# A change to a kernel

A Trainium2 kernel in Tile. Each change is traced through the code before it is run; then its result is given, and at the end why.

## The inputs

From the reference program:

~~~python
D_MODEL = 1024
BATCH = 1
SEQ = 512
DEPTH = 2
CHUNK = 64
SGU_GROUPS = 4
SGU_GROUP_DIM = 64
SGU_WIDTH = SGU_GROUPS * SGU_GROUP_DIM
SGU_BLOCK = 128
RET_HEADS = 4
RET_KDIM = 64
RET_VDIM = 64
POOL_WINDOWS = (2, 4, 8, 16)
POOL_GROUP_DIM = 64
POOL_WIDTH = 4 * POOL_GROUP_DIM
MLA_HEADS = 4
MLA_Q_RANK = 256
MLA_KV_RANK = 128
MLA_NOPE_DIM = 64
MLA_ROPE_DIM = 32
MLA_V_DIM = 64
Q_BLOCK = 128
ROPE_BASE = 10000.0
N_BRANCH = 4
BRANCH_WIDTH = 256
D_FF = 2816
PLE_DIM = 256
ALPHA = (2 * DEPTH) ** 0.25
BETA = (8 * DEPTH) ** -0.25
LN_EPS = 1e-5
RMS_EPS = 1e-6
GN_EPS = 1e-5
IN_SIZES = (SGU_WIDTH, SGU_WIDTH,
            RET_HEADS * RET_KDIM, RET_HEADS * RET_KDIM, RET_HEADS * RET_VDIM, RET_HEADS * RET_VDIM,
            POOL_WIDTH,
            MLA_Q_RANK, MLA_KV_RANK, MLA_ROPE_DIM,
            N_BRANCH * D_MODEL)
IN_COLS = sum(IN_SIZES)
kernel_name = 'hybrid_gated_streaming_block'
~~~

The reference program's inputs, by name, type and shape:

~~~text
x: float32 [1, 512, 1024]
p: float32 [2, 1, 512, 256]
positions: int32 [1, 512]
ffn1_up: float32 [2, 1024, 5632]
ffn1_down: float32 [2, 2816, 1024]
ln1_g: float32 [2, 1024]
ln1_b: float32 [2, 1024]
w_in: float32 [2, 1024, 6304]
sgu_ln_g: float32 [2, 256]
sgu_ln_b: float32 [2, 256]
sgu_w: float32 [2, 4, 128, 128]
sgu_b: float32 [2, 4, 128]
pool_w: float32 [2, 4, 64, 64]
pool_scale: float32 [2, 256]
mla_q_norm: float32 [2, 256]
mla_kv_norm: float32 [2, 128]
mla_w_uq: float32 [2, 256, 384]
mla_w_ukv: float32 [2, 128, 512]
w_branch: float32 [2, 4, 256, 1024]
w_out: float32 [2, 1024, 1024]
ln2_g: float32 [2, 1024]
ln2_b: float32 [2, 1024]
ffn2_up: float32 [2, 1024, 5632]
ffn2_down: float32 [2, 2816, 1024]
w_ple_gate: float32 [2, 1024, 1024]
w_ple: float32 [2, 256, 1024]
ln3_g: float32 [2, 1024]
ln3_b: float32 [2, 1024]
~~~

## The kernel

This version passes the check below. Parts that the changes do not touch are left out, as marked.

~~~python
import math
from contextlib import ExitStack
import numpy as np
import concourse.bass as bass
import concourse.tile as tile
from concourse import mybir
F32 = mybir.dt.float32
F32R = mybir.dt.float32r
I32 = mybir.dt.int32
AF = mybir.ActivationFunctionType
ALU = mybir.AluOpType
AX = mybir.AxisListType
PSUM = bass.MemoryType.PSUM
DRAM = bass.MemoryType.DRAM
P = 128
D = 1024
KD = D // P
SEQ = 512
NT = SEQ // P
DEPTH = 2
NFF = 22
ALPHA2 = 2.0 * float(np.float32((2 * DEPTH) ** 0.25))
CHUNKS = ((0, 6), (6, 12), (12, 18), (18, 22))
HT = SEQ // 2
HK = KD // 2
# ... lines 26 to 31 stand in the diff
        self.gen, self.ready, self.done = gen, 0.0, False
class Weave:
    def __init__(self):
        self.now, self.chains, self.depth = 0.0, [], 0
    def tick(self, us):
        self.now += us
        if self.depth == 0:
            for c in list(self.chains):
                if not c.done and c.ready <= self.now:
                    self.step(c)
    def step(self, c):
        self.depth += 1
        try:
            wait = next(c.gen)
            c.ready = self.now + wait
        except StopIteration:
            c.done = True
            self.chains.remove(c)
        self.depth -= 1
    def spawn(self, gen):
        c = Chain(gen)
        self.chains.append(c)
        self.step(c)
        return c
    def need(self, *cs):
        for c in cs:
            while not c.done:
                self.now = max(self.now, c.ready)
                self.step(c)
class Trunk:
    def __init__(self, tc, ctx, t):
# ... lines 63 to 65 left out
        self.ring = pool(name="ring", bufs=1)
        self.small = pool(name="small", bufs=4)
# ... lines 68 to 70 left out
        self.qh, self.ql = [c.tile([P, 7, HK, HT], F32R, tag=q, name=q) for q in ("qh", "ql")]
        self.z = [c.tile([P, D], F32, tag=f"z{i}", name=f"z{i}") for i in range(NT)]
# ... lines 73 to 75 left out
        self.more, self.nslot, self.nstage = None, 0, 0
        self.scratch = [self.dram.tile([P, D], F32, tag=f"xs{i}", name=f"xs{i}") for i in range(NT)]
        self.w = Weave()
    def bank(self, name, shape=None):
        return self.psum.tile(shape or [P, 512], F32, tag="b", name=name)
# ... lines 81 to 83 left out
        return [p.tile([P, 1024], F32R, tag=q, name=q, bufs=n) for q in ("whi", "wlo")]
# ... lines 85 to 87 left out
        return p.tile([P, 1024], F32, tag="stage", name="stage", bufs=n)
    def halves(self, src, n):
        h, lo = self.slot()
        self.split(h[:, :n], lo[:, :n], src[:, :n])
        return h, lo
    def weights(self, src, n=1024):
        s = self.stage()
        self.nc.sync.dma_start(out=s[:, :n], in_=src)
        return self.halves(s, n)
    def mm3(self, ps, lh, ll, rh, rl, start, stop, **more):
        mm = self.nc.tensor.matmul
        mm(ps, lh, rl, start=start, stop=False, **more)
        mm(ps, ll, rh, start=False, stop=False, **more)
        mm(ps, lh, rh, start=False, stop=stop, **more)
        self.w.tick(3 * max(ps.free_size() / 2370.0, 0.105))
    def mm(self, ps, l, r, start, stop):
        self.nc.tensor.matmul(ps, l, r, start=start, stop=stop)
# ... lines 105 to 108 left out
    def split(self, hi, lo, src):
        self.nc.scalar.copy(hi, src)
        self.nc.vector.tensor_tensor(lo, src, hi.bitcast(F32), op=ALU.subtract)
# ... lines 112 to 117 left out
        return self.extra.enter_context(self.tc.tile_pool(name="more", bufs=1, reuse_waits="tile"))
    def rstd(self, var, eps, n, name):
        nc = self.nc
        r = self.small.tile([P, n], F32, tag="rs" + name, name="rs" + name)
# ... lines 122 to 124 left out
    def begin(self, up, fp):
        v = self.nc.vector
        ws = [self.slot() for _ in range(4)]
        raw = [self.stage() for q in range(4)]
        ps = [self.bank("up") for _ in range(4)]
        warm = fp.tile([P, 2, SEQ], F32, tag="cc", name="warm", bufs=3)
        self.nc.vector.memset(warm, 0.0)
        warm = warm[:, 0].bitcast(F32R)
        for _ in range(12):
            self.nc.tensor.matmul(ps[3], warm[:, :P], warm, start=True, stop=True)
        xs = [fp.tile([P, HK, SEQ], F32, tag="h", name=f"x0_{q}", bufs=3) for q in range(2)]
        def part(w, q, k):
            c = 512 * (q // 2) + P * (k % HK)
            return w[2 * (q % 2) + k // HK][:, c:c + P]
        for kk in range(KD // 2):
            x = xs[kk // 2][:, 2 * (kk % 2):2 * (kk % 2) + 2, :]
            def weight(q):
                c = 512 * (q // 2) + 256 * (kk % 2)
                n, c = 2 * (q % 2) + kk // 2, slice(c, c + 256)
                self.nc.sync.dma_start(out=raw[n][:, c], in_=up[0][:, n, c])
                self.split(ws[n][0][:, c], ws[n][1][:, c], raw[n][:, c])
            weight(0)
            for j in range(2):
                k = 2 * kk + j
                self.nc.sync.dma_start(out=x[:, j, :], in_=self.t["xT"][:, k, :])
                sl = (slice(None), slice(0, 4, 3) if k < HK else slice(1, 3), k % HK, slice(None))
                self.split(self.qh[sl], self.ql[sl], x[:, j, :].rearrange("p (c n) -> p c n", c=2))
            for q in range(1, 4):
                weight(q)
        for kk in range(KD // 2):
            for q, p in enumerate(ps):
                for k in (2 * kk, 2 * kk + 1):
                    for c in range(2):
                        h, lo = self.x(k, c)
                        self.mm3(p[:, c * HT:(c + 1) * HT], part([w[0] for w in ws], q, k),
                                 part([w[1] for w in ws], q, k), h, lo, k == 0 and c == 0, k == KD - 1,
                                 skip_group_check=True)
        for j in range(0, HK, 2):
            b = [[xs[r][:, j:j + 2, c * HT:(c + 1) * HT] for c in range(2)] for r in range(2)]
            t = self.sums(2)
            v.tensor_tensor(t[0], b[0][0], b[0][1], op=ALU.subtract)
            self.combine(t, b[0][1], b[1][0], b[1][1])
            for c in range(4):
                self.split(self.qh[:, 3 + c, j:j + 2, :], self.ql[:, 3 + c, j:j + 2, :], t[c])
        return ps
    def sums(self, nk):
        a, b = [self.stage().rearrange("p (c k n) -> p c k n", c=2, k=nk) for _ in range(2)]
        return [a[:, 0], b[:, 0], a[:, 1], b[:, 1]]
    def combine(self, t, b12, b21, b22):
        v = self.nc.vector
        v.tensor_tensor(t[2], b22, b12, op=ALU.subtract)
        v.scalar_tensor_tensor(t[1], t[0], -1.0, b22, op0=ALU.mult, op1=ALU.subtract)
        v.scalar_tensor_tensor(t[3], t[1], -1.0, b21, op0=ALU.mult, op1=ALU.subtract)
    def blocks(self, src, n):
        add = lambda o, x, y: self.nc.vector.tensor_tensor(o[:, :n], x[:, :n], y[:, :n], op=ALU.add)
# ... lines 180 to 183 left out
        early = (yield) or self.more is None
        a11 = get(0)
        yield self.halves(a11, n)
        a12 = get(1)
        yield self.halves(a12, n)
# ... lines 189 to 195 left out
        yield self.halves(a11, n)
        yield self.halves(s1, n)
        yield self.halves(a21, n)
# ... lines 199 to 201 left out
        yield self.halves(a12, n)
        yield self.halves(a22, n)
    def unit(self, src, n, tok, c11, c12, c22, early=False):
        nc = self.nc
        v = nc.vector
        sides, wide = (2, n // 4) if tok else (n // 512, HT)
        bank = lambda q: self.bank(q, [P, sides * wide])
        both = lambda ps: ps.rearrange("p (j n) -> p j n", j=sides)
        ws = self.blocks(src, n)
        next(ws)
        where = {"B11": 0, "B21": 1, "B22": 2, "T1": 3, "T2": 4, "T3": 5, "T4": 6}
        def product(ps, b, first, w):
            q = where[b]
            for j in range(sides):
                if tok and q < 2:
                    self.ready(j)
                for k in range(HK):
                    if tok:
                        s, c = slice(j * P, (j + 1) * P), slice(k * wide, (k + 1) * wide)
                        ops = self.qh[:, q, k, s], self.ql[:, q, k, s], w[0][:, c], w[1][:, c]
                    else:
                        c = slice(j * 512 + k * P, j * 512 + (k + 1) * P)
                        ops = w[0][:, c], w[1][:, c], self.qh[:, q, k, :], self.ql[:, q, k, :]
                    self.mm3(ps[:, j * wide:(j + 1) * wide], *ops, first and j == 0 and k == 0, k == HK - 1,
                             skip_group_check=True)
        X, Z = bank("sX"), bank("sZ")
        self.ready(*(range(NT // 2) if not tok else ()))
        product(X, "B11", True, ws.send(early))
        nc.scalar.copy(c11, both(X))
        product(Z, "B21", True, next(ws))
        v.tensor_tensor(c11, both(Z), c11, op=ALU.add)
        yield
        self.ready(*range(NT))
        Y = bank("sY")
        product(X, "T2", False, next(ws))
        nc.scalar.copy(c12, both(X))
        product(Y, "T1", True, next(ws))
        nc.scalar.copy(c22, both(Y))
        product(X, "T3", False, next(ws))
        v.scalar_tensor_tensor(c22, both(X), -1.0, c22, op0=ALU.mult, op1=ALU.subtract)
        product(Y, "B22", False, next(ws))
        v.tensor_tensor(c12, both(Y), c12, op=ALU.add)
        product(X, "T4", False, next(ws))
        yield both(X)
    def tok_unit(self, src, n, raw, early=False):
# ... lines 247 to 249 left out
        yield
        self.nc.scalar.activation(raw[:, 0:2, w:], next(u), AF.Copy, scale=-1.0)
        yield
# ... lines 253 to 256 left out
    def trig(self, scratch):
# ... lines 258 to 261 left out
        two_pi = 2.0 * math.pi
        def parts(v, n, bits):
            out = []
            for _ in range(n):
                m, e = math.frexp(v)
                q = math.trunc(m * 2 ** bits) / 2 ** bits * 2.0 ** e
                out.append(q)
# ... lines 269 to 276 left out
        if scratch is not None:
# ... lines 278 to 288 left out
            def rnd(k, src, scale):
                v.tensor_scalar(k, src, scale, magic, op0=ALU.mult, op1=ALU.add)
# ... lines 291 to 304 left out
            v.tensor_tensor(s, r, e, op=ALU.subtract)
# ... lines 306 to 308 left out
            v.tensor_tensor(r, r, e, op=ALU.subtract)
# ... lines 310 to 320 left out
            v.tensor_scalar(s, s, -1.0, 0.5 * math.pi, op0=ALU.mult, op1=ALU.add)
# ... lines 322 to 325 left out
    def load_gb(self, gb, l, which):
        self.aside(gb[:, 0, :], self.t[f"ln{which}_g"][l].partition_broadcast(P))
        self.aside(gb[:, 1, :], self.t[f"ln{which}_b"][l].partition_broadcast(P))
    def affine(self, gb, i):
        z, pin = self.z[i], self.tc.keep_in_program_order
        pin(self.nc.vector.tensor_tensor(z, z, gb[:, 0, :], op=ALU.mult))
        pin(self.nc.vector.tensor_tensor(z, z, gb[:, 1, :], op=ALU.add))
    def gains(self, l, which):
        gb = self.small.tile([P, 2, KD], F32, tag="gbT", name="gbT", bufs=2)
        self.aside(gb, self.t["lnT"][l, which - 1])
        return gb
    def stats(self, z, i, half):
        if half == 0:
            self.st[i] = self.small.tile([P, 2, 6], F32, tag="st", name="st", bufs=5)
        self.nc.vector.bn_stats(self.st[i][:, half, :], z[:, half * 512:(half + 1) * 512])
    def norm_last(self, z, i, g, b):
        nc = self.nc
        mv = self.small.tile([P, 2], F32, tag="mv", name="mv")
        nc.vector.bn_aggr(mv, self.st[i])
        r = self.rstd(mv[:, 1:2], 4e-5, 1, "ln")
        cols = [slice(j * 512, (j + 1) * 512) for j in range(2)]
        for c in cols:
            nc.vector.scalar_tensor_tensor(z[:, c], z[:, c], mv[:, 0:1], g[:, c], op0=ALU.subtract, op1=ALU.mult)
        for c in cols:
            nc.vector.scalar_tensor_tensor(z[:, c], z[:, c], r[:, 0:1], b[:, c], op0=ALU.mult, op1=ALU.add)
            nc.sync.dma_start(out=self.t["out"][i][:, c], in_=z[:, c])
# ... lines 352 to 365 stand in the diff
            self.split(part(self.qh, q), part(self.ql, q), src)
        yield 6.5
        for j in range(2):
            ps = self.bank("lnT", [P, 4, P])
# ... lines 370 to 380 stand in the diff
        (h11, l11), (h21, l21), (h22, l22), (h12, l12) = [
            (self.qh[:, q].bitcast(F32), self.ql[:, q].bitcast(F32)) for q in range(4)]
        t1, t2, t3, t4 = t
        def put(q, src):
            self.split(self.qh[:, q], self.ql[:, q], src)
        v.tensor_tensor(t1, h11, h12, op=sub)
        v.tensor_tensor(t1, t1, l12, op=sub)
        v.tensor_tensor(t1, t1, l11, op=add)
        v.scalar_tensor_tensor(t2, t1, -1.0, h22, op0=ALU.mult, op1=sub)
        v.tensor_tensor(t2, t2, l22, op=sub)
        put(4, t2)
        v.tensor_tensor(t3, h22, h12, op=sub)
        v.tensor_tensor(t3, t3, l12, op=sub)
        v.tensor_tensor(t3, t3, l22, op=add)
        put(5, t3)
        v.scalar_tensor_tensor(t4, t2, -1.0, h21, op0=ALU.mult, op1=sub)
# ... lines 397 to 402 stand in the diff
        q = ((0, 3), (1, 2))[k // HK][c]
        return self.qh[:, q, k % HK, :], self.ql[:, q, k % HK, :]
    def tok_proj(self, name, src, n):
        ws = [self.weights(src[pr], 2 * n) for pr in range(4)]
        for i in range(NT):
            self.ready(i)
            s = slice((i % 2) * P, (i % 2 + 1) * P)
            ps = self.bank(name)
            for k in range(KD):
                w, m = ws[k // 2], slice((k % 2) * n, (k % 2 + 1) * n)
                h, lo = self.x(k, i // 2)
                self.mm3(ps[:, :n], h[:, s], lo[:, s], w[0][:, m], w[1][:, m], k == 0, k == KD - 1)
            yield i, ps
    def ready(self, *toks):
        if self.ln:
            self.w.need(*(self.ln[i] for i in toks))
    def ffn(self, l, which, last):
        pool = lambda n: self.tc.tile_pool(name=f"{n}{l}{which}", bufs=1, reuse_waits="tile")
        if which == 2:
            with pool("ple") as pp:
                self.ple(l, self.z, pp)
        with pool("ffn") as fp:
            self.ffn_body(l, which, last, fp, self.z)
    def ffn_body(self, l, which, last, fp, z):
# ... lines 427 to 433 stand in the diff
        def finish(pr, cc, X, nb):
            nc.scalar.activation(cc, cc, AF.Silu)
            h[pr] = fp.tile([P, 2, 2, SEQ], F32R, tag="h", name="hp", bufs=3)
            v.scalar_tensor_tensor(side(cc[:, 0]), X, -1.0, side(cc[:, 0]), op0=ALU.mult, op1=ALU.mult)
            v.tensor_tensor(cc[:, 1], cc[:, 1], nb, op=ALU.mult)
            halves = lambda x: x.rearrange("p j (c n) -> p c j n", c=2)
            self.split(halves(h[pr][:, 0]), halves(h[pr][:, 1]), cc.rearrange("p c (j n) -> p c j n", j=2))
        def down(k0, k1, first):
            prs = range(k0 // 2, k1 // 2)
            for half in range(2):
                ps = [self.bank(f"dn{i}") for i in range(NT)]
                for pr in prs:
                    w = self.weights(dn[pr, half])
                    for i in range(NT):
                        for j in range(2):
                            s, m = slice(i * P, (i + 1) * P), slice(j * 512, (j + 1) * 512)
                            self.mm3(ps[i], h[pr][:, 0, j, s], h[pr][:, 1, j, s], w[0][:, m], w[1][:, m],
# ... lines 451 to 457 left out
        def down_last(k0, k1, gb):
            prs = range(k0 // 2, k1 // 2)
            self.nslot = 4
            ws = {(pr, half): self.weights(dn[pr, half]) for half in range(2) for pr in prs}
            self.ln = []
            for i in range(NT):
# ... lines 464 to 467 left out
                for half, pr in order:
                    if pr == prs[0]:
                        ps[half] = self.bank(f"dn{i}")
                    w = ws[pr, half]
                    for j in range(2):
                        s, m = slice(i * P, (i + 1) * P), slice(j * 512, (j + 1) * 512)
                        self.mm3(ps[half], h[pr][:, 0, j, s], h[pr][:, 1, j, s], w[0][:, m], w[1][:, m],
# ... lines 475 to 477 left out
                        v.tensor_tensor(zs, zs, ps[half], op=ALU.add)
                        self.stats(z[i], i, half)
                if last:
                    self.norm_last(z[i], i, gb[:, 0, :], gb[:, 1, :])
                else:
                    self.ln.append(self.w.spawn(self.norm(z[i], i, gb, which == 1)))
        def rows(at=l):
            gb = fp.tile([P, 2, D], F32, tag="h", name="gb", bufs=3)
            self.load_gb(gb, at, 3)
            return gb
        if which == 1 and l:
            gb = rows(l - 1)
        for ci, (k0, k1) in enumerate(CHUNKS):
            first, tail = ci == 0, ci == len(CHUNKS) - 1
            if tail:
# ... lines 493 to 512 stand in the diff
                cc = fp.tile([P, 2, SEQ], F32, tag="cc", name="cc", bufs=3)
                nb = fp.tile([P, SEQ], F32, tag="nb", name="nb", bufs=2)
# ... lines 515 to 539 stand in the diff
        gb = pp.tile([P, 2, D], F32, tag="gb", name="gb")
        self.load_gb(gb, l, 2)
        for half in range(2):
            ph, pl = [q.rearrange("p (k n) -> p k n", k=2) for q in self.weights(t["pT"][l])]
            wp = self.weights(t["wple"][l, half])
            for i in range(NT):
                s = slice(i * P, (i + 1) * P)
                pw = self.bank("pw")
                for k in range(2):
                    m = slice(k * 512, (k + 1) * 512)
                    self.mm3(pw, ph[:, k, s], pl[:, k, s], wp[0][:, m], wp[1][:, m], k == 0, k == 1)
                nc.scalar.copy(pws[half][:, i, :], pw)
        for half in range(2):
            for i, pg in self.tok_proj("pg", t["wpg"][l, :, half], 512):
                if half == 0:
                    self.affine(gb, i)
                tg = pp.tile([P, 512], F32, tag="tg", name="tg", bufs=2)
                nc.scalar.activation(tg, pg, AF.Tanh, scale=0.5)
# ... lines 558 to 560 left out
        self.right_sums(self.four([self.stage() for _ in range(4)]))
    def rope(self, o, x, i, half, col, pool, nh):
        c = self.cos[:, i, col:col + half].unsqueeze(1).to_broadcast([P, nh, half])
        s = self.sin[:, i, col:col + half].unsqueeze(1).to_broadcast([P, nh, half])
        tt = pool.tile([P, 2, nh, half], F32, tag="t2", name="rt", bufs=T2)
        t1, t2 = tt[:, 0], tt[:, 1]
# ... lines 567 to 572 left out
        v.tensor_tensor(o1, o1, t1, op=ALU.subtract)
        v.tensor_tensor(o2, o2, t2, op=ALU.add)
    def to_feature(self, y, src, i):
        ps = self.bank("yT", [P, 2, P])
        for k in range(2):
            self.transpose(ps[:, k, :], src[:, k * P:(k + 1) * P])
        sl = (slice(None), slice(0, 2), slice(i * P, (i + 1) * P))
        self.split(y[0][sl], y[1][sl], ps)
    def mix(self, l):
        nc, t, tc = self.nc, self.t, self.tc
        spawn, need = self.w.spawn, self.w.need
        with ExitStack() as outer:
            op_ = outer.enter_context(ExitStack())
            op = op_.enter_context(tc.tile_pool(name=f"mixo{l}", bufs=1, reuse_waits="tile"))
            def pair(b):
                return [op.tile([P, 2, SEQ], F32R, tag=f"y{j}", name=f"y{b}{j}", bufs=2) for j in range(2)]
            accs = {f: self.z[f // 2][:, (f % 2) * 512:(f % 2 + 1) * 512] for f in range(KD)}
            def branch(b, y, first=False, final=None):
                v = nc.vector
                for q in range(2):
                    wb = self.weights(t["wbr"][l, b, q])
                    G = op.tile([P, 4, SEQ], F32, tag="gate", name="gate")
                    a, c = slice(0, HT), slice(HT, SEQ)
                    u = self.unit(t["wg"][l, b, q], 1024, False, G[:, 0:2, a], G[:, 0:2, c], G[:, 2:4, c])
                    next(u)
                    nc.scalar.activation(G[:, 2:4, a], next(u), AF.Tanh, scale=-0.5)
                    nc.scalar.activation(G[:, 0:2, :], G[:, 0:2, :], AF.Tanh, scale=0.5)
                    nc.scalar.activation(G[:, 2:4, c], G[:, 2:4, c], AF.Tanh, scale=0.5)
                    for j in range(4):
                        f = 4 * q + j
                        ps = self.bank("br")
                        for k in range(2):
                            m = slice((2 * j + k) * P, (2 * j + k + 1) * P)
                            self.mm3(ps, wb[0][:, m], wb[1][:, m], y[0][:, k, :], y[1][:, k, :], k == 0, k == 1)
                        out = accs[f] if first else G[:, j, :]
                        v.scalar_tensor_tensor(out, G[:, j, :], 1.0, ps, op0=ALU.add, op1=ALU.mult)
                        if not first:
                            v.tensor_tensor(accs[f], accs[f], G[:, j, :], op=ALU.add)
                        if final is not None:
                            self.split(final[:, 0, f, :], final[:, 1, f, :], accs[f])
            with tc.tile_pool(name=f"chain{l}", bufs=1, reuse_waits="tile") as cp:
                y2, y0 = pair(2), pair(0)
# ... lines 615 to 621 stand in the diff
                y3 = pair(3)
                c3 = self.mla(l, cp, y3)
                branch(0, y0)
                raw = {}
                for q in ("qk", "vg"):
                    raw[q] = cp.tile([P, NT, 512], F32, tag="big8", name=q, bufs=3)
                    for u in self.tok_unit(t["w" + q][l], 1024, raw[q]):
                        pass
                need(c3[0])
                need(*c3[1])
                y1 = pair(1)
                c1 = self.retention(l, cp, y1, raw["qk"], raw["vg"])
                branch(3, y3)
                need(c1[0])
                need(*c1[1])
            z = self.z
            with tc.tile_pool(name=f"tail{l}", bufs=1, side="right", reuse_waits="tile") as mp:
                mg = mp.tile([P, 2, KD, SEQ], F32R, tag="mg", name="mg")
                gb = mp.tile([P, 2, D], F32, tag="gb", name="gb")
                self.load_gb(gb, l, 1)
# ... lines 642 to 646 left out
                for half in range(2):
                    ps = [self.bank(f"wo{i}") for i in range(NT)]
                    def mm(pr, w, i):
                        for k in (2 * pr, 2 * pr + 1):
                            s, m = slice(i * P, (i + 1) * P), slice((k % 2) * 512, (k % 2 + 1) * 512)
                            self.mm3(ps[i], mg[:, 0, k, s], mg[:, 1, k, s], w[0][:, m], w[1][:, m],
                                     k == 0, k == KD - 1)
# ... lines 654 to 658 left out
                    for pr in range(4 - len(late)):
                        w = self.weights(t["wo"][l, pr, half])
                        for i in range(NT):
                            mm(pr, w, i)
                    for i in range(0 if half else NT):
                        self.affine(gb, i)
                    if half:
                        self.more, self.nslot, self.ln = more, 4, []
                    ws = {pr: self.weights(t["wo"][l, pr, half]) for pr in late}
                    for i in range(NT):
                        for pr in late:
                            mm(pr, ws[pr], i)
                        add(i)
                        if half:
                            self.ln.append(spawn(self.norm(z[i], i, gT, False)))
    def mla_begin(self, l, cp):
        self.ml = cp.tile([P, NT, 416], F32, tag="big8", name="mlap", bufs=3)
        for i, ps in self.tok_proj("mlap", self.t["wm"][l], 416):
            self.nc.scalar.copy(self.ml[:, i], ps[:, :416])
    def mla(self, l, cp, y):
# ... lines 679 to 686 left out
        def heads(i, ps):
            s = slice(i * P, (i + 1) * P)
            ss = self.small.tile([P, 2], F32, tag="ss", name="ss")
            cn = cp.tile([P, 384], F32, tag="t2", name="cn", bufs=T2)
            nc.scalar.activation(cn[:, :256], ps[:, :256], AF.Square, accum_out=ss[:, 0:1])
            nc.scalar.activation(cn[:, 256:], ps[:, 256:384], AF.Square, accum_out=ss[:, 1:2])
# ... lines 693 to 698 left out
            yield 5.5
            pt = self.bank("cT", [P, 3, P])
# ... lines 701 to 704 left out
            self.split(ch, cl, pt)
            if not up:
                up.extend((self.weights(t["w_uq"][l], 768), self.weights(t["w_ukv"][l], 512)))
            wq, wkv = up
            yield 2.5
            pq = self.bank("pq", [P, 4, 96])
            for k in range(2):
                m = slice(384 * k, 384 * k + 384)
                self.mm3(pq.rearrange("p h d -> p (h d)"), ch[:, k, :], cl[:, k, :], wq[0][:, m], wq[1][:, m],
                         k == 0, k == 1)
            qs = cp.tile([P, 4, 96], F32, tag="t2", name="qs", bufs=T2)
            nc.scalar.copy(qs[:, :, :64], pq[:, :, :64])
            self.rope(qs[:, :, 64:], pq[:, :, 64:], i, 16, 32, cp, 4)
            pk = self.bank("pk", [P, 4, P])
            self.mm3(pk.rearrange("p h d -> p (h d)"), ch[:, 2, :], cl[:, 2, :], wkv[0][:, :512], wkv[1][:, :512],
                     True, True)
            ks = cp.tile([P, 4, 96], F32, tag="t2", name="ks", bufs=T2)
            nc.scalar.copy(ks[:, :, :64], pk[:, :, :64])
            nc.gpsimd.tensor_copy(ks[:, :, 64:], kpe[:, i, :].unsqueeze(1).to_broadcast([P, 4, 32]))
            v.tensor_copy(vs[:, i], pk[:, :, 64:])
            yield 3.0
            for src, dst, sc in ((qs, qT, QSCALE), (ks, kT, 1.0)):
                pt = self.bank("qkT", [P, 4, P])
                for h in range(4):
                    self.transpose(pt[:96, h, :], src[:, h, :])
                nc.scalar.activation(dst[:96, :, s], pt[:96], AF.Copy, scale=sc)
        def finish(i, pv, sm):
# ... lines 732 to 738 stand in the diff
            a, bq = [], []
            items = [(i, h) for i in range(NT) for h in range(4)]
            state = {}
            for step in range(len(items) + 2):
                if step < len(items):
                    i, h = items[step]
                    n = (i + 1) * P
                    self.w.need(*ready[:i + 1])
                    sc = self.bank("sc")
                    self.mm(sc[:, :n], qT[:96, h, i * P:n], kT[:96, h, :n], True, True)
                    if h == 0:
                        state[i] = (self.small.tile([P, 4], F32, tag="sm", name="sm"), self.bank("pv", [P, 4, 64]))
                    sm = state[i][0]
                    v.memset(sc[0:64, n - 64:n], -1e30)
                    mx = self.small.tile([P, 1], F32, tag="mx", name="mx")
                    v.tensor_reduce(mx, sc[:, :n], axis=AX.X, op=ALU.max, negate=True)
                    pr = cp.tile([P, SEQ], F32, tag="t2", name="pr", bufs=T2)
                    nc.scalar.activation(pr[:, :n], sc[:, :n], AF.Exp, bias=mx, accum_out=sm[:, h:h + 1])
                    a.append((i, h, pr))
                if bq:
# ... lines 759 to 762 left out
                    if h == 3:
                        fin.append(self.w.spawn(finish(i, pv, sm)))
                if step >= 1 and step <= len(items):
                    i, h, pr = a.pop(0)
                    n = (i + 1) * P
                    pt = self.bank("prT")
                    for j in range(i + 1):
                        self.transpose(pt[:, j * P:(j + 1) * P], pr[:, j * P:(j + 1) * P])
                    pT = cp.tile([P, SEQ], F32, tag="t2", name="pT", bufs=T2)
                    v.tensor_copy(pT[:, :n], pt[:, :n])
                    bq.append((i, h, pT))
                yield 3.0
        fin = []
        up = []
        qT = cp.tile([P, 4, SEQ], F32, tag="big8", name="qT", bufs=3)
        kT = cp.tile([P, 4, SEQ], F32, tag="big8", name="kT", bufs=3)
        ready = [self.w.spawn(heads(i, raw[:, i])) for i in range(NT)]
        return self.w.spawn(attend(ready)), fin
    def retention(self, l, cp, y, qk, vg):
# ... lines 782 to 796 left out
        def heads(i):
            x = qk[:, i].rearrange("p (h d) -> p h d", d=64)
            self.rope(x, x, i, 32, 0, cp, 8)
            yield 3.0
        ready = [self.w.spawn(heads(i)) for i in range(NT)]
        def finish(i, o, far):
            yt = cp.tile([P, 4, 64], F32, tag="t2", name="yt", bufs=T2)
            if far is not None:
                v.tensor_tensor(yt, far, per_head(1), op=ALU.mult)
                v.tensor_tensor(yt, yt, o, op=ALU.add)
                o = yt
            sb = self.small.tile([P, 4, 6], F32, tag="gst", name="gst", bufs=2)
            mv = self.small.tile([P, 4, 2], F32, tag="gmv", name="gmv", bufs=2)
            for h in range(4):
                v.bn_stats(sb[:, h, :], o[:, h, :])
                v.bn_aggr(mv[:, h, :], sb[:, h, :])
            r = self.rstd(mv[:, :, 1], 1e-5, 4, "gn")
# ... lines 814 to 820 stand in the diff
            for i in range(NT):
                self.w.need(ready[i])
                x = qk[:, i]
                kz = cp.tile([P, 4, P], F32, tag="t2", name="kz", bufs=T2)
                qf = cp.tile([P, 2, P], F32, tag="t2", name="qf", bufs=T2)
                nc.gpsimd.memset(kz[64:, 0:4:2, :], 0.0)
                nc.gpsimd.memset(kz[:64, 1:4:2, :], 0.0)
                pt = self.bank("rT", [P, 4, P])
                for k in range(4):
                    self.transpose(pt[:, k, :], x[:, k * P:(k + 1) * P])
                nc.scalar.copy(qf, pt[:, 0:2, :])
                nc.scalar.copy(kz[:64, 0:4:2, :], pt[:64, 2:4, :])
                nc.scalar.copy(kz[64:, 1:4:2, :], pt[64:, 2:4, :])
                if i < 3:
                    ke = cp.tile([P, 4, 64], F32, tag="t2", name="ke", bufs=T2)
                    v.tensor_tensor(ke, x[:, 256:].rearrange("p (h d) -> p h d", d=64), per_head(0), op=ALU.mult)
                    ke = ke.rearrange("p h d -> p (h d)")
                yield 2.5
                sc = self.bank("rs", [P, 4, P])
# ... lines 840 to 844 left out
                if i:
                    far = self.bank("rf", [P, 4, 64])
                    for pr in range(2):
                        self.mm(far[:, 2 * pr:2 * pr + 2, :], qf[:, pr, :], st[(i - 1) % 2][:, pr, :], True, True)
                if i < 3:
                    kv = self.bank("rkv", [P, 2, P])
                    for pr in range(2):
                        c = slice(pr * P, (pr + 1) * P)
                        self.mm(kv[:, pr, :], ke[:, c], vg[:, i, c], True, True)
                    for pr in range(2):
                        for e in range(2):
                            c = slice(64 * e, 64 * e + 64)
# ... lines 857 to 861 left out
                yield 3.0
                o = self.bank("ro", [P, 4, 64])
                for h in range(4):
                    self.mm(o[:, h, :], sd[:, h, :], vg[:, i, h * 64:(h + 1) * 64], True, True)
                fin.append(self.w.spawn(finish(i, o, far)))
                yield 1.0
        fin = []
        return self.w.spawn(attend()), fin
    def sgu(self, l, cp, y):
        nc, t = self.nc, self.t
        v = nc.vector
        wT = cp.tile([P, 4, P], F32, tag="swT", name="swT")
        gb = cp.tile([P, 4, P], F32, tag="sgb", name="sgb").rearrange("p (a c) b -> p a (c b)", a=2)
        bs = cp.tile([P, 4], F32, tag="sbs", name="sbs")
        self.aside(wT, t["sgu_wT"][l])
        nc.gpsimd.affine_select(wT, wT, pattern=[[0, 4], [1, P]], base=0, channel_multiplier=-1,
                                compare_op=ALU.is_ge, fill=0.0)
        self.aside(gb[:, 0, :], t["sgu_ln_g"][l].partition_broadcast(P))
        self.aside(gb[:, 1, :], t["sgu_ln_b"][l].partition_broadcast(P))
        self.aside(bs, t["sgu_bT"][l])
        uv = cp.tile([P, NT, 512], F32, tag="big8", name="uv", bufs=3)
        for i, ps in self.tok_proj("suv", t["wuv"][l], 512):
# ... lines 884 to 892 stand in the diff
            mv = self.small.tile([P, 2], F32, tag="smv", name="smv")
            vv = uv[:, i, 256:]
            v.bn_stats(st, vv)
            v.bn_aggr(mv, st)
            r = self.rstd(mv[:, 1:2], 1e-5, 1, "sg")
            v.scalar_tensor_tensor(vv, vv, mv[:, 0:1], gb[:, 0, :], op0=ALU.subtract, op1=ALU.mult)
            v.scalar_tensor_tensor(vv, vv, r[:, 0:1], gb[:, 1, :], op0=ALU.mult, op1=ALU.add)
        def mixing():
            yield 14.0
            ys = cp.tile([P, NT, 256], F32, tag="t4", name="ys", bufs=1)
            for g in range(4):
                ps = self.bank("smx", [P, NT, 64])
                self.mm(ps, wT[:, g, :], uv[:, :, 256 + g * 64:256 + (g + 1) * 64], True, True)
                v.scalar_tensor_tensor(ys[:, :, g * 64:(g + 1) * 64], ps, bs[:, g:g + 1],
                                       uv[:, :, g * 64:(g + 1) * 64], op0=ALU.add, op1=ALU.mult)
            yield 6.0
            for i in range(NT):
                self.to_feature(y, ys[:, i, :], i)
                yield 1.0
        return self.w.spawn(mixing())
    def pooling(self, l, cp, y):
# ... lines 914 to 917 left out
        for gi in range(4):
            q = slice((gi % 2) * 64, (gi % 2 + 1) * 64)
# ... lines 920 to 924 left out
        def windows(m, ps):
            z = cp.tile([P, 16 + SEQ], F32, tag="t2", name="pz", bufs=T2)
            s1 = cp.tile([P, 16 + SEQ], F32, tag="t2", name="ps1", bufs=T2)
            s2 = cp.tile([P, 16 + SEQ], F32, tag="t2", name="ps2", bufs=T2)
# ... lines 929 to 932 left out
            for step in range(1 + 2 * m):
                v.tensor_tensor(nxt[:, 16:], cur[:, 16:], cur[:, 16 - sh:16 - sh + SEQ], op=ALU.add)
                cur, nxt, sh = nxt, (s2 if nxt is s1 else s1), sh * 2
            v.tensor_tensor(nxt[64:, 16:], cur[64:, 16:], cur[64:, 16 - sh:16 - sh + SEQ], op=ALU.add)
            v.tensor_copy(nxt[:64, 16:], cur[:64, 16:])
            pl = cp.tile([P, SEQ], F32, tag="t2", name="ppl", bufs=T2)
            v.scalar_tensor_tensor(pl, nxt[:, 16:], inv[:, m, 16:17], z[:, 16:], op0=ALU.mult, op1=ALU.subtract)
            v.tensor_tensor(pl[:, :16], nxt[:, 16:32], inv[:, m, :16], op=ALU.mult)
            v.tensor_tensor(pl[:, :16], pl[:, :16], z[:, 16:32], op=ALU.subtract)
            yield 13.0
            po = self.bank("ppo")
            self.mm(po, wp[:, m, :], pl, True, True)
            hi, lo = y[0][:, m, :], y[1][:, m, :]
            nc.scalar.activation(hi, po, AF.Copy, scale=psc[:, m:m + 1])
            v.scalar_tensor_tensor(lo, po, psc[:, m:m + 1], hi.bitcast(F32), op0=ALU.mult, op1=ALU.subtract)
        cs = []
        for m in range(2):
            w = self.weights(t["wp"][l, m])
            ps = self.bank("pp")
            self.ready(*range(NT))
            for c in range(2):
                for k in range(KD):
                    q = slice(k * P, (k + 1) * P)
                    self.mm3(ps[:, c * HT:(c + 1) * HT], w[0][:, q], w[1][:, q], *self.x(k, c),
                             k == 0 and c == 0, k == KD - 1, skip_group_check=True)
            cs.append(self.w.spawn(windows(m, ps)))
# ... lines 959 to 991 left out
def layout(a):
# ... lines 993 to 995 left out
    x = a["x"].reshape(SEQ, D)
    o["x"] = x.reshape(NT, P, D)
    o["xT"] = x.reshape(SEQ, KD, P).transpose(2, 1, 0)
    o["pT"] = a["p"].reshape(L, SEQ, 2, P).transpose(0, 3, 2, 1).reshape(L, P, 2 * SEQ)
    o["pos"] = a["positions"].reshape(NT, P).T
    def stat(w, nm):
        lead, nk = w.shape[:-2], w.shape[-2] // P
        n = len(lead)
        w = w.reshape(*lead, nk, P, nm, P)
        w = w.transpose(*range(n), n + 2, n + 1, n, n + 3)
        return w.reshape(*lead, nm, P, nk * P)
# ... lines 1007 to 1010 left out
    for q in (1, 2):
        w = a[f"ffn{q}_up"].reshape(L, 2, 4, P, 2, NFF // 2, 2, P)
        o[f"up{q}"] = w.transpose(0, 5, 3, 4, 1, 6, 2, 7).reshape(L, NFF // 2, P, 4, D)
        o[f"dn{q}"] = mov(a[f"ffn{q}_down"], 512)
    w = a["w_in"]
    def feat(w, sides):
        lead = w.shape[:-2]
        w = w.reshape(*lead, 2, HK, P, 2, sides, P)
        n = len(lead)
        w = w.transpose(*range(n), n + 2, n + 3, n, n + 4, n + 1, n + 5)
        return w.reshape(*lead, P, 4, sides * 512)
    def tok(w):
        m = w.shape[-1] // 2
        w = w.reshape(L, 2, HK, P, 2, m).transpose(0, 3, 4, 1, 2, 5)
        return w.reshape(L, P, 4, HK * m)
# ... lines 1026 to 1030 left out
    o["wg"] = feat(w[:, :, 2208:].reshape(L, D, 8, 512).transpose(0, 2, 1, 3), 2).reshape(L, 4, 2, P, 4, D)
    o["wbr"] = (stat(a["w_branch"], KD).reshape(L, 4, 2, 4, P, 256).transpose(0, 1, 2, 4, 3, 5)
                .reshape(L, 4, 2, P, D))
# ... lines 1034 to 1042 left out
    ln = np.stack([np.stack([a[f"ln{q}_{k}"] for k in "gb"], 1) for q in (1, 2, 3)], 1)
    o["lnT"] = ln.reshape(L, 3, 2, KD, P).transpose(0, 1, 4, 2, 3)
# ... lines 1045 to 1049 left out
def kernel(**inputs):
# ... lines 1051 to 1056 left out
    t["out"] = nc.dram_tensor("out", (NT, P, D), F32, kind="ExternalOutput").ap()
# ... lines 1058 to 1060 left out
    return np.asarray(r.results[0]["out"]).reshape(1, SEQ, D)
~~~

## The check

Each version is built for the chip and then run in the instruction-level simulator with its race detector on. The run must end, and the outputs must be finite and agree with the reference within bounds. A version can fail by a data race, a semaphore race, a deadlock, NaN or inf, wrong values, a read of memory that it has not written, or a refusal by the build. The simulator fills memory that was never written with NaN and refuses most reads of bytes that still belong to an earlier tile. Tile gives a tile its slot at its first write; tiles of one tag take their slots in the order in which the code first writes them, while other ready work may be reordered; a deadlock over slots is found when the kernel is built. The race detector takes semaphore waits and drains, with what follows from them, as order. Queue order serves between TensorE's matmuls and transposes, except in the row-tile case below; on another engine it does not order a compute instruction's write after an earlier compute instruction's read, whatever the distance. It also counts as data races, when nothing orders them, two engines on one PSUM bank and 32-partition quadrant, reads included; two matmuls from different row tiles of one tiling mode into one bank and quadrant; and two Pool instructions in which different Q7 cores both read or both write the same 16 partitions, the cores being counted from each operand's start partition. A wait on an engine's compute instruction covers its earlier compute instructions. Most reads of SBUF or PSUM bytes last written under another tensor's name are refused, padding included.

## Change 1, to the kernel above

~~~diff
--- before.py
+++ after.py
@@ -26,6 +26,7 @@
 T2 = 7
 LATE = 4
 GELU_C = math.sqrt(2.0 / math.pi)
+CUBE = math.sqrt(0.044715)
 QSCALE = float(np.float32(96.0 ** -0.5))
 class Chain:
     def __init__(self, gen):
@@ -352,14 +353,13 @@
     def norm(self, z, i, gb, keep):
         nc = self.nc
         mv = self.small.tile([P, 2], F32, tag="mv", name="mv")
-        nm = self.small.tile([P, 1], F32, tag="nm", name="nm")
         nc.vector.bn_aggr(mv, self.st[i])
         r = self.rstd(mv[:, 1:2], 4e-5, 1, "ln")
-        nc.vector.scalar_tensor_tensor(nm, mv[:, 0:1], -1.0, r, op0=ALU.mult, op1=ALU.mult)
-        for c in (slice(0, 512), slice(512, D)):
-            nc.scalar.activation(z[:, c], z[:, c], AF.Identity, scale=r[:, 0:1], bias=nm[:, 0:1])
+        nc.vector.tensor_scalar(z, z, mv[:, 0:1], r[:, 0:1], op0=ALU.subtract, op1=ALU.mult)
+        xf = None
         if keep:
             self.aside(self.scratch[i], z)
+            xf = z.rearrange("p (k n) -> p k n", k=KD)
         s = slice((i % 2) * P, (i % 2 + 1) * P)
         part = lambda x, q: x[:, q, :, s]
         def put(q, src):
@@ -370,11 +370,12 @@
             for q in range(4):
                 k = 4 * j + q
                 self.transpose(ps[:, q, :], z[:, k * P:(k + 1) * P])
+            out = xf[:, 4 * j:4 * j + 4, :] if keep else ps
             for q in range(4):
                 k = 4 * j + q
-                nc.scalar.activation(ps[:, q, :], ps[:, q, :], AF.Identity, scale=gb[:, 0, k:k + 1],
+                nc.scalar.activation(out[:, q, :], ps[:, q, :], AF.Identity, scale=gb[:, 0, k:k + 1],
                                      bias=gb[:, 1, k:k + 1])
-            put(j if i < NT // 2 else 3 - j, ps)
+            put(j if i < NT // 2 else 3 - j, out)
             yield 1.0
     def right_sums(self, t):
         v, sub, add = self.nc.vector, ALU.subtract, ALU.add
@@ -397,6 +398,21 @@
         v.tensor_tensor(t4, t4, l21, op=sub)
         put(6, t4)
         put(3, t1)
+    def row_sums(self):
+        v, sub = self.nc.vector, ALU.subtract
+        done = []
+        for i in range(NT // 2):
+            a, b = [q.rearrange("p (r k n) -> p r k n", r=2, k=HK) for q in (self.z[i], self.z[i + 2])]
+            (b11, b21), (b12, b22) = [(q[:, 0], q[:, 1]) for q in (a, b)]
+            v.tensor_tensor(b11, b11, b12, op=sub)
+            v.tensor_tensor(b12, b22, b12, op=sub)
+            v.scalar_tensor_tensor(b22, b11, -1.0, b22, op0=ALU.mult, op1=sub)
+            v.scalar_tensor_tensor(b21, b22, -1.0, b21, op0=ALU.mult, op1=sub)
+            done.append((b11, b22, b12, b21))
+        for q in (1, 2, 3, 0):
+            for i, t in enumerate(done):
+                s = slice(i * P, (i + 1) * P)
+                self.split(self.qh[:, 3 + q, :, s], self.ql[:, 3 + q, :, s], t[q])
     def four(self, tiles):
         return [q.rearrange("p (k n) -> p k n", k=HK) for q in tiles]
     def x(self, k, c):
@@ -427,7 +443,7 @@
         nc, t = self.nc, self.t
         v = nc.vector
         up, dn = t[f"up{which}"][l], t[f"dn{which}"][l]
-        lead = 2 if which == 1 else 0
+        lead = (2 + 2 * l) if which == 1 else 0
         alpha = ALPHA2 if which == 1 else None
         h = {}
         side = lambda q: q.rearrange("p (j n) -> p j n", j=2)
@@ -493,20 +509,21 @@
                 gb = rows() if last else self.gains(l, 1 if which == 1 else 3)
             if first and lead:
                 if l == 0:
-                    ps = self.begin(up, fp)
+                    self.lead(self.begin(up, fp), h, fp, 0)
                 else:
-                    ws = [self.weights(up[0][:, q, :]) for q in range(4)]
-                    ps = [self.bank("up") for _ in range(4)]
-                    for c in range(2):
-                        self.ready(2 * c, 2 * c + 1)
-                        for q, p in enumerate(ps):
-                            for k in range(KD):
-                                w, m = ws[2 * (q % 2) + k // HK], 512 * (q // 2) + P * (k % HK)
-                                xh, xl = self.x(k, c)
-                                self.mm3(p[:, c * HT:(c + 1) * HT], w[0][:, m:m + P], w[1][:, m:m + P], xh, xl,
-                                         k == 0 and c == 0, k == KD - 1, skip_group_check=True)
+                    ws = [[self.weights(up[r][:, q, :]) for q in range(4)] for r in range(2)]
+                    for r in range(2):
+                        ps = [self.bank("up") for _ in range(4)]
+                        for c in range(2):
+                            self.ready(2 * c, 2 * c + 1)
+                            for q, p in enumerate(ps):
+                                for k in range(KD):
+                                    w, m = ws[r][2 * (q % 2) + k // HK], 512 * (q // 2) + P * (k % HK)
+                                    xh, xl = self.x(k, c)
+                                    self.mm3(p[:, c * HT:(c + 1) * HT], w[0][:, m:m + P], w[1][:, m:m + P], xh, xl,
+                                             k == 0 and c == 0, k == KD - 1, skip_group_check=True)
+                        self.lead(ps, h, fp, r)
                     self.right_sums(self.four([self.stage() for _ in range(4)]))
-                self.lead(ps, h, fp)
                 k0 = lead
             units = []
             for tt in range(k0, k1, 2):
@@ -515,25 +532,25 @@
                 u = self.unit(up[tt // 2], 1024, False, side(cc[:, 0]), side(cc[:, 1]), side(nb))
                 units.append((tt, u, cc, nb))
             for tt, u, cc, nb in units:
-                if lead and l == 0 and tt == 2 * lead:
+                if lead and l == 0 and tt == 4:
                     self.constants(z[3])
                     self.load_rows(t["x"])
                 next(u)
+                for i in range(NT) if lead and l and tt == lead else ():
+                    self.affine(gb, i)
                 finish(tt // 2, cc, next(u), nb)
-                for i in range(NT) if lead and l and tt == 2 else ():
-                    self.affine(gb, i)
             k0 = CHUNKS[ci][0]
             if tail:
                 down_last(k0, k1, gb)
             else:
                 down(k0, k1, first)
-    def lead(self, ps, h, fp):
-        h[0] = fp.tile([P, 2, 2, SEQ], F32R, tag="h", name="hp", bufs=3)
+    def lead(self, ps, h, fp, r):
+        h[r] = fp.tile([P, 2, 2, SEQ], F32R, tag="h", name="hp", bufs=3)
         cc = fp.tile([P, 2, SEQ], F32, tag="cc", name="cc", bufs=3)
         for q in range(2):
             self.nc.scalar.activation(cc[:, q], ps[2 * q], AF.Silu)
             self.nc.vector.tensor_tensor(cc[:, q], cc[:, q], ps[2 * q + 1], op=ALU.mult)
-        self.split(h[0][:, 0], h[0][:, 1], cc)
+        self.split(h[r][:, 0], h[r][:, 1], cc)
     def ple(self, l, z, pp):
         nc, t = self.nc, self.t
         pws = [pp.tile([P, NT, 512], F32, tag=f"pws{q}", name="pws") for q in range(2)]
@@ -615,7 +632,7 @@
                 c0 = self.sgu(l, cp, y0)
                 c2 = self.pooling(l, cp, y2)
                 self.mla_begin(l, cp)
-                self.right_sums(self.four(self.z))
+                self.row_sums()
                 need(*c2)
                 branch(2, y2, True)
                 need(c0)
@@ -732,7 +749,7 @@
             v.reciprocal(sm, sm)
             yt = cp.tile([P, 4, 64], F32, tag="t2", name="yt", bufs=T2)
             v.tensor_tensor(yt, pv, sm.unsqueeze(2).to_broadcast([P, 4, 64]), op=ALU.mult)
-            yield 1.5
+            yield 4.0
             self.to_feature(y, yt.rearrange("p h e -> p (h e)"), i)
         def attend(ready):
             yield 3.0
@@ -814,7 +831,7 @@
             v.tensor_tensor(yt, o, mv[:, :, 0:1].to_broadcast([P, 4, 64]), op=ALU.subtract)
             v.tensor_tensor(yt, yt, r.unsqueeze(2).to_broadcast([P, 4, 64]), op=ALU.mult)
             v.tensor_tensor(yt, yt, vg[:, i, 256:].rearrange("p (h e) -> p h e", e=64), op=ALU.mult)
-            yield 6.0
+            yield 9.0
             self.to_feature(y, yt.rearrange("p h e -> p (h e)"), i)
         def attend():
             yield 2.0
@@ -884,9 +901,8 @@
             xh = cp.tile([P, 512], F32, tag="t2", name="sxh", bufs=T2)
             sq = cp.tile([P, 512], F32, tag="t2", name="ssq", bufs=T2)
             nc.scalar.activation(xh, ps, AF.Copy, scale=0.5)
-            nc.scalar.activation(sq, ps, AF.Square)
-            v.tensor_scalar(sq, sq, 0.044715, 1.0, op0=ALU.mult, op1=ALU.add)
-            v.tensor_tensor(sq, sq, xh, op=ALU.mult)
+            nc.scalar.activation(sq, ps, AF.Square, scale=CUBE)
+            v.scalar_tensor_tensor(sq, sq, 1.0, xh, op0=ALU.add, op1=ALU.mult)
             nc.scalar.activation(sq, sq, AF.Tanh, scale=2.0 * GELU_C)
             v.scalar_tensor_tensor(uv[:, i, :], sq, 1.0, xh, op0=ALU.add, op1=ALU.mult)
             st = self.small.tile([P, 6], F32, tag="sst", name="sst")
~~~

### Trace

1. Hunks in order.
   - `CUBE` constant.
   - `norm`: `nm` goes; one DVE `tensor_scalar` normalises `z`; with `keep`, the ACT affine lands in `z` (`xf`) instead of PSUM.
   - New `row_sums`, on `z[0..3]` and `qh/ql` blocks 3 to 6.
   - `ffn_body`: `lead` becomes `2 + 2 * l`; for l=1, two blocks of up-weights (8 slots), two rounds of 4 banks, `lead` once per round, `right_sums` afterwards.
   - `affine` moves ahead of `finish`; the `constants` test becomes `tt == 4`.
   - `lead` takes `r` and writes `h[r]` (tag `h`).
   - `mix` calls `row_sums`.
   - Two yields grow: 1.5 to 4.0 and 6.0 to 9.0.
   - GELU drops one DVE instruction (tag `t2`).

2. `norm`, arithmetic. `tensor_scalar(z, z, mv[:, 0:1], r[:, 0:1], subtract, mult)` gives (z − mean)·rstd, which equals the old r·z + (−mean·r). Both pointer scalars are fp32, and the Trainium skill's Vector engine page requires the two to share a dtype. `mv` is written by `bn_aggr` and `r` by `rstd` just above. No reader of `nm` remains in the printed code.

3. `norm` with `keep`. Does writing `xf` destroy data still needed? `self.aside(self.scratch[i], z)` reads `z` before the overwrite, so the row copy is the same normalised, ungained one as before. At j=0 the four transposes read `z[:, 0:512]` into `lnT`, then ACT writes `xf[:, 0:4, :]`, the same 512 columns. At j=1 both touch 512:1024. The writes follow the transposes and the DMA in the code, on tracked tiles, so Tile places the waits. PE reads, the DMA read and ACT writes are on separate engines, but each pair shares the tile `z[i]` and therefore has an edge. `put` then reads `out` of shape [P,4,P] into `part` of [P,HK,P], and HK=4. Without `keep`, `out` is `ps`, unchanged.

4. `row_sums`, layout. After `norm`, `z[i][p, k, n]` holds feature 128k+p of token 128i+n. For i=0, `a` is `z[0]` and `b` is `z[2]`: r=0 holds k 0..3 and r=1 holds k 4..7, so b11, b21 come from tokens 0..127 and b12, b22 from tokens 256..383. In `x`, block 0 is (k<4, c=0), 1 is (k≥4, c=0), 2 is (k≥4, c=1) and 3 is (k<4, c=1). These match B11, B21, B22, B12. For i=1, `z[1]` and `z[3]` fill columns 128..255, so all 256 columns of `s` are covered.

5. `row_sums`, arithmetic.
   - b11 becomes T1 = B11−B12.
   - b12 becomes T3 = B22−B12.
   - b22 becomes −T1−B22, as `right_sums` forms T2.
   - b21 becomes −T2−B21, as T4.

   b12's original is used by T1 first, and b22's original is used for T3 before it is overwritten. The tuple (b11, b22, b12, b21) with `3 + q` puts T1 at 3, T2 at 4, T3 at 5 and T4 at 6, agreeing with `where`. Each element is read and written in place at one address. Overlap is exact, not shifted, so the Vector page's warning about partial overlap does not bite.

6. Is `z` complete and free there? `mla_begin` runs `tok_proj`, which calls `self.ready(i)` for i=0..3, so all four norm chains have emitted their `xf` writes. Block 3, which held B12, is overwritten after pooling, SGU and MLA projections emitted their reads. Afterwards `branch(2, y2, True)` writes `accs` over `z`, after the splits read it. The old call also used `z` as scratch here, so the row copy already had to come back from `scratch`; the reload is in lines left out.

7. l=1 lead: do eight weight slots lock up? Slot counts are in lines left out. Suppose fewer than eight are free: `ws[1][k]`'s split waits for a `ws[0]` slot. Its readers are the r=0 matmuls, which need only `ws[0]`, `x(k,c)` from the norm chains, and banks. None needs `ws[1]`, and the printed norm steps take neither slots nor stages. Other ready work may go ahead of the blocked split, so `ws[0]` is released. No cycle closes on the printed lines.

8. Banks in the rounds. r=0 opens 4 `up` banks; c=0 starts with `k == 0 and c == 0`, c=1 overwrites columns whose bits are clear, as the Trainium skill's PSUM page describes for disjoint columns. `lnT` banks come between them and are closed by `put`. r=1 takes 4 more after `lead` emitted the reads of r=0. `right_sums` replaces block 3 only after both rounds read B12, and needs 4 stages as before.

9. Tag `h`, bufs=3, at l=1. First writes run: `gb` (DMA), `h[0]`, `h[1]`, then `h[2]`. The fourth must wait for `gb`. `h[2]` is written in `finish(2, …)` for tt=4, and `affine(gb, i)` for i=0..3 is emitted before it when `tt == lead` = 4. So every reader of `gb` precedes the write needing its slot. The pinned adds depend on `gb` and the finished norms, not on `h[2]`. `z` is still row-major here, since that norm came from `which == 2` without `keep`. Tag `cc`: two `lead` tiles and one unit tile, three in all.

10. Indices. l=1: `h[0]`, `h[1]` from `up[0]`, `up[1]`, then the unit at tt=4 gives `h[2]`; `down(0, 6)` reads 0..2. l=0: lead 2, units 2 and 4, and `2 * lead` was 4, so `constants` stays in place. Later chunks start at 6, 12, 18 and their `tt` never equals `lead`.

11. Longer yields: can held `yt` tiles exhaust the 7 slots of `t2`? `need(c1[0])` steps `attend` alone, so `yt` may pile up. At i=2, two `yt` plus kz, qf, ke and possibly one in lines 840-844 make 6. At i=3, three `yt` plus kz, qf and one make 6, then the fourth `yt` makes 7. In MLA, three `yt` plus pr, previous pr and pT make 6; the other tiles free through instructions already emitted. Seven is not exceeded.

12. GELU. `Square` with scale √0.044715 gives 0.044715x²; (that + 1)·xh is the old product. `CUBE` is a module constant and all operands are SBUF, apart from `ps` on ACT as before.

13. Weighing. Sums, layout, slot order and name ownership all close. The riskiest new access is ACT writing `xf` over `z` behind the `scratch` DMA and transposes; it closes because `self.aside(self.scratch[i], z)` and the transposes are emitted earlier on the same tracked tile. What remains is the unseen slot count behind the eight weight tiles. The forecast is a pass.

Verdict before the run: it passes the check (chance of passing: 83 in 100).

### Result

The version passed the check.

## Why change 1 passed

A near version deadlocked:

~~~text
DeadlockException: Deadlock detected!
Tile whi_12729 (needed by I-12731, InstTensorCopy from kernel.py::111) is waiting for a slot of tag 'whi' (without tag= or offset=, a tile's tag is its name) of pool 'more' (bufs=2); all of that tag's slots are held by whi_12491, whi_12529.
Tile hp_12412 (needed by I-12415, InstTensorCopy from kernel.py::111) is waiting for a slot of tag 'h' of pool 'ffn11' (bufs=3); all of that tag's slots are held by gb_11666, hp_11957, hp_12161.
[cut]
~~~

From that version to this one:

~~~diff
--- before.py
+++ after.py
@@ -537,7 +537,7 @@
                     self.load_rows(t["x"])
                 next(u)
-                finish(tt // 2, cc, next(u), nb)
                 for i in range(NT) if lead and l and tt == lead else ():
                     self.affine(gb, i)
+                finish(tt // 2, cc, next(u), nb)
             k0 = CHUNKS[ci][0]
             if tail:
~~~

The fragile place is the order around tag `h` (`bufs=3`) in the l=1 lead. Its slots go to `gb`, then `h[0]` and `h[1]`. `finish` at tt=4 first writes the fourth tile, `h[2]`, which needs the slot of `gb`. Here `self.affine(gb, i)` runs for all four `i` between `next(u)` and `finish(tt // 2, cc, next(u), nb)`, so every reader of `gb` precedes that write.

The near version calls `finish` first, with `affine` after it. Its message says that `hp_12412` waits for tag `h` of pool `ffn11`, whose slots are held by `gb_11666`, `hp_11957` and `hp_12161`: the gain and bias rows and the two lead blocks. The affine instructions, pinned by `keep_in_program_order`, then stand behind a split that needs the slot they would free. The `whi` wait on pool `more`, with both slots held, is likely the backlog behind that: later weights are to be split while the matmuls that would free the slots lie further on. The message is cut, so that link is likely only.

That a slot is taken at the first write comes from the statement of the check. That it is kept until the last reader is inferred from the message, which shows `gb_11666` still holding its slot.

On a chip. No chip run of this version is shown, and a pass in the simulator leaves that open.

The trace in hindsight. The forecast was right. Step 9 decided it: it listed `gb`, `h[0]`, `h[1]`, `h[2]` against three slots and closed on `affine` preceding `finish`, the very swap that separates the near version.

Step 7 is incomplete rather than shown false: it supposed a slot count from lines left out. The result settles that the eight weight pairs do not deadlock the build. Step 11 counted a tile "possibly" in left-out lines; the pass settles that no slot deadlock follows there. Step 6 leaned on the unseen reload of `scratch`. The tag order and `row_sums` algebra recount correctly. Step 3 overstates that "each pair" has an edge: the transposes and the `scratch` copy both only read `z`, so they need none between them, and the edges that matter are from each of them to the ACT writes.

To carry over. When a change makes one more tile of a shared tag live before an older tile's last reader, list the first writes of that tag against `bufs` and check that every reader of the tile to be evicted is written before the write that needs its slot or can go ahead of it, which readers pinned in program order behind that write cannot.
